# A change to a kernel

A Trainium2 kernel in raw Bass. Each change is traced through the code before it is run; then its result is given, and at the end why.

## The inputs

From the reference program:

~~~python
D_MODEL = 1024
BATCH = 1
SEQ = 128
DEPTH = 4
DEC_BATCH = 1
DEC_SEQ = 128
PAST_LEN = 128
GRID_W = 64
N_MIXERS = 3
N_POOL_LAYERS = (DEPTH + 2) // 3
N_ATTN_LAYERS = (DEPTH + 1) // 3
N_FOURIER_LAYERS = DEPTH // 3
POOL_WINDOWS = (2, 4, 8, 16)
POOL_GROUPS = 4
POOL_CH = D_MODEL // POOL_GROUPS
HEAD_DIM = 64
N_HEADS = D_MODEL // HEAD_DIM
WIN_ROWS = 8
WIN_COLS = 16
FOURIER_GROUPS = 4
N_EXPERTS = 16
N_EXPERT_GROUPS = 4
EXPERTS_PER_GROUP = N_EXPERTS // N_EXPERT_GROUPS
TOP_K = 2
D_EXPERT = 512
EPS = 1e-6
ATTN_SCALE = HEAD_DIM ** -0.5
kernel_name = 'hybrid_pool_natten_fourier_moe_dit_step'
_drawn_inputs = setup_inputs
def setup_inputs(seed: int = 0) -> dict:
    key = jax.random.key(seed)
    kk = jax.random.split(key, 24)
    D = D_MODEL
    def nrm(k, shape, s):
        return jax.random.normal(k, shape, jnp.float32) * s
    return {
        'x_prompt': nrm(kk[0], (BATCH, SEQ, D), 1.0),
        'x_sample': nrm(kk[1], (DEC_BATCH, DEC_SEQ, D), 1.0),
        'cache_k': nrm(kk[2], (DEC_BATCH, N_ATTN_LAYERS, PAST_LEN, N_HEADS, HEAD_DIM), 1.0),
        'cache_v': nrm(kk[3], (DEC_BATCH, N_ATTN_LAYERS, PAST_LEN, N_HEADS, HEAD_DIM), 1.0),
        'c': nrm(kk[4], (DEC_BATCH, D), 1.0),
        'c_ctx': nrm(kk[5], (D,), 1.0),
        'ada_w': nrm(kk[6], (DEPTH, D, 6 * D), 0.5 * D ** -0.5),
        'ada_b': nrm(kk[7], (DEPTH, 6 * D), 0.01),
        'norm1_g': 1.0 + nrm(kk[8], (DEPTH, D), 0.1),
        'norm2_g': 1.0 + nrm(kk[9], (DEPTH, D), 0.1),
        'pool_w': nrm(kk[10], (N_POOL_LAYERS, POOL_GROUPS, POOL_CH, POOL_CH), POOL_CH ** -0.5),
        'pool_scale': 1.0 + nrm(kk[11], (N_POOL_LAYERS, D), 0.1),
        'attn_wqkv': nrm(kk[12], (N_ATTN_LAYERS, D, 3 * D), D ** -0.5),
        'attn_wo': nrm(kk[13], (N_ATTN_LAYERS, D, D), D ** -0.5),
        'attn_rpb': nrm(kk[14], (N_ATTN_LAYERS, N_HEADS, 2 * WIN_ROWS - 1, 2 * WIN_COLS - 1), 0.1),
        'fourier_w': nrm(kk[15], (N_FOURIER_LAYERS, D, D), D ** -0.5),
        'router_w': nrm(kk[16], (D, N_EXPERTS), D ** -0.5),
        'router_b': nrm(kk[17], (N_EXPERTS,), 0.01),
        'moe_w_gate': nrm(kk[18], (DEPTH, N_EXPERTS, D, D_EXPERT), D ** -0.5),
        'moe_w_up': nrm(kk[19], (DEPTH, N_EXPERTS, D, D_EXPERT), D ** -0.5),
        'moe_w_down': nrm(kk[20], (DEPTH, N_EXPERTS, D_EXPERT, D), D_EXPERT ** -0.5),
        'final_norm_g': 1.0 + nrm(kk[21], (D,), 0.1),
    }
def setup_inputs(seed=0):
    import zlib
    import numpy as np
    out = dict(_drawn_inputs(seed))
    spreads = {}
    factors = {}
    for name, (base, spread) in spreads.items():
        noise = np.random.default_rng([zlib.crc32(name.encode()), seed]).standard_normal(out[name].shape)
        drawn = base * np.exp(spread * noise) if base else spread * noise
        out[name] = __import__('jax').numpy.asarray(drawn.astype(out[name].dtype))
    for name, factor in factors.items():
        out[name] = (out[name] * factor).astype(out[name].dtype)
    return out
~~~

## The kernel

This version passes the check below. Parts that the changes do not touch are left out, as marked.

~~~python
from contextlib import ExitStack
import numpy as np
import concourse.bass as bass
from concourse import mybir
F32 = mybir.dt.float32
F32R = mybir.dt.float32r
I32 = mybir.dt.int32
ALU = mybir.AluOpType
ACT = mybir.ActivationFunctionType
AX_X = mybir.AxisListType.X
P = 128
D = 1024
DB = D // P
SEQ = 128
NSEQ = 2
T = NSEQ * SEQ
DEPTH = 4
HEADS = 16
HD = 64
# ... lines 20 to 22 left out
NG = E // GROUP
F = 512
FB = F // P
SLOTS = 64
# ... lines 27 to 32 left out
KINDS = [l % 3 for l in range(DEPTH)]
HALF = D // 2
RING = 12
UNIT = 2048
THIRDS = 3
ADA_UNITS = DB
def ada_units(t):
    return [("ada", t, b) for b in range(ADA_UNITS)]
def matrix_units(name, c):
# ... lines 42 to 53 stand in the diff
    for kind, h in ([("gate", 0), ("up", 0), ("gate", 1), ("up", 1)] if block == "gu" else [("dn", 0), ("dn", 1)])
]
NU = len(GROUP_UNITS)
AT_IN_GROUP = {u: i for i, u in enumerate(GROUP_UNITS)}
LAYER_UNITS = NG * NU
UNIT_AT, EXPERTS_AT, FIRST_OF_LAYER = {}, [], []
_n = 0
for _l in range(DEPTH):
# ... lines 62 to 64 left out
        _n += 1
    EXPERTS_AT.append(_n)
# ... lines 67 to 78 stand in the diff
VALS = NSEQ * NG + NSEQ
def host_constants():
    i = np.arange(P)
    base = np.zeros((P, C_END), np.float32)
# ... lines 83 to 122 left out
def build(nc, x_prompt, x_sample, cache_k, cache_v, c, c_ctx, ada_w, ada_b, norm1_g, norm2_g, pool_w,
# ... lines 124 to 127 left out
    with ctx:
        def sb(name, shape, dt=F32, stack=ctx):
            return stack.enter_context(nc.sbuf_tensor(name, shape, dt))
        def sem(name):
            return ctx.enter_context(nc.semaphore(name))
        x = sb("x", [P, NSEQ, D])
        ring = sb("ring", [P, RING, UNIT])
        const = sb("const", [P, C_END])
        mods = sb("mods", [P, DEPTH, 6 * DB, NSEQ])
        amul = sb("amul", [P, DEPTH, 2, DB, NSEQ])
# ... lines 138 to 141 left out
        gb = sb("gb", [P, NSEQ, D])
        y = gb[:, 0, :].rearrange("p (s d) -> p s d", s=NSEQ)
        g2x = sb("g2x", [P, NSEQ, HALF])
        grow = sb("grow", [P, 2, 512])
# ... lines 146 to 169 left out
        ident = const[:, C_IDENT:C_IDENT + P]
# ... lines 171 to 174 left out
        before = const[:, C_BEFORE:C_BEFORE + 16]
# ... lines 176 to 179 left out
            hT = sb("hT", [P, DB, T], F32, moe)
            xh = sb("xh", [P, NSEQ, D], F32, moe)
# ... lines 182 to 193 left out
        with ExitStack() as at:
            sb("at_hT", [P, DB, T], F32, at)
            soft = sb("soft", [P, 2, 2, 3 * P], F32, at)
            pT = sb("pT", [P, 2, 2, 3 * P], F32, at)
            qT = sb("qT", [P, DB, T], F32, at)
            kT = sb("kT", [P, DB, T], F32, at)
            vtok = sb("vtok", [P, NSEQ, D], F32, at)
            ckT = sb("ckT", [P, DB, SEQ], F32, at)
            bias = sb("bias", [P, HEADS, P], F32, at)
            ck = sb("ck", [P, D], F32, at)
            cv = sb("cv", [P, D], F32, at)
# ... lines 205 to 209 left out
        with ExitStack() as pl:
            sb("pl_hT", [P, DB, T], F32, pl)
            sb("pl_xh", [P, NSEQ, D], F32, pl)
            ztok = sb("ztok", [P, 4, NSEQ, 256], F32, pl)
            sb("pl_experts", [P, 8 * D], F32, pl)
            kpool = sb("kpool", [P, 4, P], F32, pl)
            vrow = sb("vrow", [P, P], F32, pl)
            rpad = sb("rpad", [HEADS, 3, P], F32, pl)
# ... lines 218 to 224 stand in the diff
        part_sums = xh[:, 0, 0:T]
        oT, knew = hT, ck
        gain = hT[:, 0:4, :].rearrange("p b t -> p (b t)")
        ps = ctx.enter_context(nc.psum_tensor("ps", [P, 8, 512], F32))
# ... lines 229 to 243 left out
        s_mod = sem("s_mod")
        s_grow = sem("s_grow")
        s_bc1 = sem("s_bc1")
        s_gb = sem("s_gb")
        s_bc2 = sem("s_bc2")
        s_g2x = sem("s_g2x")
# ... lines 250 to 253 left out
        s_xha = sem("s_xha")
        s_xhd = sem("s_xhd")
        s_hp = sem("s_hp")
        s_ha = sem("s_ha")
        s_hd = sem("s_hd")
# ... lines 259 to 279 left out
        s_o = sem("s_o")
# ... lines 281 to 286 stand in the diff
        s_out0 = sem("s_out0")
# ... lines 288 to 321 left out
        CLOSES = [1, 3, 5, 7, 17, 19]
# ... lines 323 to 328 stand in the diff
        @block.sync
# ... lines 330 to 436 left out
        def _(ac):
# ... lines 438 to 451 left out
            def normed_rows(n, src):
# ... lines 453 to 457 left out
                for r in range(2):
                    nc.scalar.activation(xh[:, 0, r * HALF:(r + 1) * HALF], src[r], ACT.Copy, scale=rs[:, 0:1]).then_inc(s_xha, 1)
# ... lines 460 to 467 left out
            def new_rows():
                for r in range(2):
                    nc.scalar.activation(X_ROWS[r], SUMS[r], ACT.Copy).then_inc(s_xa, 1)
# ... lines 471 to 493 stand in the diff
                    ac.wait_ge(s_z, 3 * j + g + 1)
                    nc.scalar.activation(ztok[:, g, :, :].rearrange("p s n -> p (s n)"), ps[:, B_ACC + g, :],
                                         ACT.Copy).then_inc(s_za, 1)
# ... lines 497 to 501 left out
            def projected(l):
                for i in range(4):
                    ac.wait_ge(s_xr, XR_BEFORE[l] + i + 1)
                    cc, s = i // 2, i % 2
                    square(x[:, s, cc * HALF:(cc + 1) * HALF], s, cc, cc * HALF, HALF)
            def attention(l, base):
                def empty(i, dst, src):
                    nc.scalar.activation(dst, src, ACT.Copy).then_inc(s_ja, 1)
                def part(i):
                    return ps[:, job_bank(i), :].rearrange("p (d t) -> p d t", d=2)
                for i in (0, 2):
                    ac.wait_ge(s_job, JOB_DONE[i])
                    empty(i, qT[:, 2 * i:2 * i + 2, :], part(i))
# ... lines 515 to 521 stand in the diff
                for n in range(2):
                    ac.wait_ge(s_job, JOB_DONE[K_TURNS + n])
                    empty(K_TURNS + n, knew[:, n * 512:(n + 1) * 512], ps[:, job_bank(K_TURNS + n), :])
# ... lines 525 to 531 stand in the diff
                        for half, (a, b) in enumerate(((0, P), (P, 3 * P))):
# ... lines 533 to 536 left out
                def copy_turned(hp):
# ... lines 538 to 540 left out
                    nc.scalar.activation(pT[:, hp % 2, :, :], ps[:, 0:2, 0:3 * P], ACT.Copy).then_inc(s_pts, 1)
# ... lines 542 to 544 left out
                for hp in range(PAIRS):
                    if hp + 1 < PAIRS:
# ... lines 547 to 564 stand in the diff
                    ac.wait_ge(s_kv, 32)
                nc.scalar.preload_act_table(ACT.Sigmoid)
                def high(i):
                    ac.wait_ge(s_tok, 4 * l + i + 1)
                    m = (i % 2) * 64
                    nc.scalar.activation(h_hi[:, i // 2, :].rearrange("p (b m) -> p b m", b=DB)[:, :, m:m + 64],
                                         ps[:, TOKEN_BANKS[i], :].rearrange("p (m b) -> p b m", b=DB), ACT.Copy).then_inc(s_thi, 1)
# ... lines 572 to 614 left out
            for l in range(DEPTH):
# ... lines 616 to 619 left out
                    normed_rows(0, X_ROWS)
# ... lines 621 to 627 stand in the diff
                    mixer_pool(l)
                elif KINDS[l] == 1:
                    attention(l, base)
                else:
# ... lines 632 to 639 stand in the diff
                n = ac.value_load(rounds[0:1, l:l + 1], min_val=1, max_val=MAX_ROUNDS)
# ... lines 641 to 647 left out
        def _(v):
            links = [0]
            def link(ins):
                links[0] += 1
                ins.then_inc(s_link, 1)
# ... lines 653 to 673 left out
            def normed_rows():
                for r in range(2):
                    v.tensor_scalar(xh[:, 1, r * HALF:(r + 1) * HALF], X_ROWS[r], rs[:, 1:2], None, ALU.mult).then_inc(s_xhd, 1)
            def new_rows(l, base):
# ... lines 678 to 681 left out
                link(v.scalar_tensor_tensor(xh[:, 1, HALF:D], X_ROWS[1], 1.0, X_ROWS[1], ALU.mult, ALU.mult,
                                            accum_out=ssq[:, 1, 1:2]))
# ... lines 684 to 694 stand in the diff
            def ada_rows(t, l, base):
                v.wait_ge(s_used, used(UNIT_AT[("ada", t, ADA_UNITS - 1)], l, base))
                v.wait_ge(s_adab[t % 2], 64 * (t // 2 + 1))
                v.tensor_tensor(rows[:, :], ps[:, B_ADA, :], adabr[:, t % 2, :], ALU.add).then_inc(s_rows, 1)
                of, cc = t // THIRDS, t % THIRDS
                if cc > 0:
                    v.wait_ge(s_rows, t + 1)
                half = slice(0, 64) if cc == 1 else slice(64, 128)
                if cc == 1 and KINDS[of] == 0:
                    v.wait_ge(s_psr, 32 * (of // 3 + 1))
                    v.tensor_tensor(grow[half, of % 2, :], rows[half, :], psr[half, :], ALU.mult).then_inc(s_grow, 1)
                elif cc > 0:
                    v.tensor_copy(grow[half, of % 2, :], rows[half, :]).then_inc(s_grow, 1)
            def ada_mods(t):
                of, cc = t // THIRDS, t % THIRDS
                v.wait_ge(s_adat, t + 1)
                ins = v.tensor_copy(mods[:, of, cc * 16:(cc + 1) * 16, :].rearrange("p (j m) s -> p j m s", j=4),
                                    ps[:, B_ADA, :].rearrange("p (m j r) -> p j m r", m=4, j=4)[:, :, :, 0:NSEQ])
                if cc == 1:
                    ins.then_inc(s_mod, 1)
                else:
                    link(ins)
                    which = cc // 2
                    gain = vecs[:, 16 + which * 32 + of * DB:16 + which * 32 + (of + 1) * DB]
                    v.scalar_tensor_tensor(amul[:, of, which, :, :], mods[:, of, (1 + 3 * which) * DB:(2 + 3 * which) * DB, :], 1.0,
                                           gain.unsqueeze(2).to_broadcast([P, DB, NSEQ]), ALU.add, ALU.mult).then_inc(s_mod, 1)
            def add_piece(bank_piece, gate, piece):
                link(v.tensor_tensor(gate, bank_piece, gate, ALU.mult))
                v.tensor_tensor(piece, piece, gate, ALU.add).then_inc(s_xr, 1)
            def mixer_pool(l):
                j = l // 3
                v.wait_ge(s_z, 3 * j + 2)
                v.tensor_copy(ztok[:, 1, :, :].rearrange("p s n -> p (s n)"), ps[:, B_ACC + 1, :]).then_inc(s_zd, 1)
                v.wait_ge(s_used, used(UNIT_AT[("pool", j, 0)], l, bases[l]))
                v.tensor_copy(ztok[:, 3, :, :].rearrange("p s n -> p (s n)"), ps[:, B_ACC + 3, :]).then_inc(s_zd, 1)
            def pool_added(l):
                j = l // 3
                v.wait_ge(s_gb, 4 * (l + 1))
# ... lines 733 to 746 stand in the diff
                base = bases[l]
                def closed(i, dst, src, cc):
                    v.wait_ge(s_used, used(UNIT_AT[("qkv", cc, 1)], l, base))
# ... lines 750 to 760 stand in the diff
                for b in range(4):
# ... lines 762 to 771 stand in the diff
                    if hp >= 2:
                        v.wait_ge(s_pt2, hp - 1)
                    banks = ps[:, 4 + 2 * par:6 + 2 * par, 0:3 * P]
# ... lines 775 to 780 left out
                    v.tensor_scalar(mstat[:, par, 1, :], mstat[:, par, 0, :], -1.0, None, ALU.mult).then_inc(s_max, 1)
                def normalise(hp):
# ... lines 783 to 785 left out
                    for half, (a, b) in enumerate(((0, P), (P, 3 * P))):
                        r = mstat[:, par, 0, half:4:2].unsqueeze(2).to_broadcast([P, 2, b - a])
                        ins = v.tensor_tensor(soft[:, par, :, a:b], soft[:, par, :, a:b], r, ALU.mult)
                    ins.then_inc(s_prob, 1)
                def copy_output(hp):
                    v.wait_ge(s_o, hp + 1)
                    v.tensor_copy(oT[:, hp, :], ps[:, 2, 0:T]).then_inc(s_os, 1)
# ... lines 793 to 795 left out
                for hp in range(PAIRS):
# ... lines 797 to 799 left out
                        copy_output(hp - 1)
# ... lines 801 to 815 stand in the diff
            def low(l, i):
# ... lines 817 to 822 left out
            def router(l):
                v.wait_ge(s_part, l + 1)
                v.tensor_copy(part_sums, ps[:, B_PART, 0:T]).then_inc(s_sums, 1)
# ... lines 826 to 831 left out
                at = 0
                for i in range(3):
                    m = 3 - i
                    ins = v.tensor_tensor(r_pair[:, :, at:at + m], sel[:, :, i:i + 1].to_broadcast([P, NSEQ * NG, m]),
# ... lines 836 to 864 left out
            def after_first_places(l):
# ... lines 866 to 869 left out
                for s in range(NSEQ):
                    ins = v.tensor_scalar(gx[:, :, s, :], r_w[:, s, :].rearrange("p (g e) -> p g e", g=NG),
                                          r_den[:, s:s + 1], None, ALU.mult)
                ins.then_inc(s_gx, 1)
            def rounds_of(l):
# ... lines 875 to 881 left out
                v.tensor_scalar(rounds[:, l:l + 1], r_cnt[:, 4:5], 1.0, None, ALU.add).then_inc(s_rounds, 1)
                v.wait_ge(s_rounds, l + 1)
            bases = [0]
            for l in range(DEPTH):
                base = bases[l]
                if l == 0:
                    norm_chain(0)
                    normed_rows()
                    ada_rows(0, 0, 0)
                    ada_mods(0)
                else:
# ... lines 893 to 907 stand in the diff
                    fourier(l)
                norm_chain(2 * l + 1)
                normed_rows()
# ... lines 911 to 921 stand in the diff
                def onehots(group, count):
# ... lines 923 to 982 left out
            for s in range(NSEQ):
                for r in range(2):
                    cols = slice(r * HALF, (r + 1) * HALF)
                    src = ps[:, B_ACC + r, :] if s == 0 else x[:, s, cols]
                    v.scalar_tensor_tensor(x[:, s, cols], src, rs[:, s:s + 1], gain[:, cols],
                                           ALU.mult, ALU.mult).then_inc(s_yo, 1)
        @block.tensor
        def _(pe):
# ... lines 991 to 993 left out
            def ada(t, a, b, l, base):
                if a == 0 and t > 0:
                    pe.wait_ge(s_mod, t)
                for i in range(a, b):
                    w = unit(UNIT_AT[("ada", t, i)], l, base)
                    for j in range(4):
# ... lines 1000 to 1005 stand in the diff
                    mm = pe.transpose(ps[:, B_ADA, m * P:(m + 1) * P], rows[:, m * P:(m + 1) * P], ident)
                mm.then_inc(s_adat, 1)
            def normed(n):
                for j in range(4):
# ... lines 1010 to 1040 stand in the diff
                sums_out(l)
                w = unit(UNIT_AT[("pool", j, 0)], l, base).rearrange("p (g b d) -> p g b d", g=4, b=2)
# ... lines 1043 to 1048 left out
            def pool_tokens(l):
                j = l // 3
                pe.wait_ge(s_kc, 16 if j == 0 else 48)
                for g in range(4):
                    if g % 2 == 0:
# ... lines 1054 to 1066 stand in the diff
                                mm = pe.matmul(ps[:, banks[2 * cc + s], :], src[:, 4 * h + b, s * SEQ:(s + 1) * SEQ],
# ... lines 1068 to 1072 left out
            def attention(l, base):
# ... lines 1074 to 1082 left out
                def by_channel(i, cc):
                    w = [unit(UNIT_AT[("qkv", cc, h)], l, base) for h in range(2)]
                    for n in range(2):
                        room(i + n)
                        for d in range(2):
                            for b in range(DB):
                                at = (b % 4) * 512 + (2 * n + d) * P
# ... lines 1090 to 1095 left out
                def by_token(i, cc):
                    w = [unit(UNIT_AT[("qkv", cc, h)], l, base) for h in range(2)]
                    for s in range(NSEQ):
                        room(i + s)
                        for b in range(DB):
                            at = (b % 4) * 512
# ... lines 1102 to 1105 left out
                        else:
# ... lines 1107 to 1119 stand in the diff
                for b in range(4):
                    room(FLIPS + b)
                    pe.matmul(ps[:, job_bank(FLIPS + b), :], kattn[:, 1, :], flat[:, b * 512:(b + 1) * 512],
# ... lines 1123 to 1130 left out
                for n in range(2):
                    room(K_TURNS + n)
# ... lines 1133 to 1160 stand in the diff
                        for i in range(3):
                            mm = pe.transpose(ps[:, e, i * P:(i + 1) * P], soft[:, hp % 2, e, i * P:(i + 1) * P], ident)
                    mm.then_inc(s_pt2, 1)
                def attend(hp):
# ... lines 1165 to 1177 stand in the diff
                for hp in range(PAIRS):
                    turn(hp)
# ... lines 1180 to 1222 stand in the diff
            def router(l, base):
                whole_h(2 * l + 1)
# ... lines 1225 to 1261 left out
                if l == 0:
                    ada(3, 4, ADA_UNITS, l, base)
                    ada_turn(3)
                    pe.wait_ge(s_mod, 4)
                pe.wait_ge(s_tlo, 4 * l + 4)
            pe.wait_ge(s_vec_in, 16 * N_VECTOR_LOADS)
            pe.transpose(ps[:, 0, 0:80], vrow[0:80, :], ident[0:80, 0:80]).then_inc(s_vt, 1)
            pe.wait_ge(s_cact, 1)
            base = 0
            for l in range(DEPTH):
                if l == 0:
# ... lines 1273 to 1301 stand in the diff
                    ada_turn(10)
                router(l, base)
                def group(it, g, first):
# ... lines 1305 to 1307 left out
                    at = EXPERTS_AT[l]
# ... lines 1309 to 1416 left out
                n = pe.value_load(rounds[0:1, l:l + 1], min_val=1, max_val=MAX_ROUNDS)
# ... lines 1418 to 1424 stand in the diff
_OUTS = [((1, 128, 1024), "float32"), ((1, 128, 1024), "float32"),
# ... lines 1426 to 1444 left out
~~~

## The check

Each version is built for the chip and then run in the instruction-level simulator with its race detector on. The run must end, and the outputs must be finite and agree with the reference within bounds. A version can fail by a data race, a semaphore race, a deadlock, NaN or inf, wrong values, a read of memory that it has not written, or a refusal by the build. The simulator fills memory that was never written with NaN and refuses most reads of bytes that still belong to an earlier tile. The race detector takes semaphore waits and drains, with what follows from them, as order. Queue order serves between TensorE's matmuls and transposes, except in the row-tile case below; on another engine it does not order a compute instruction's write after an earlier compute instruction's read, whatever the distance. It also counts as data races, when nothing orders them, two engines on one PSUM bank and 32-partition quadrant, reads included; two matmuls from different row tiles of one tiling mode into one bank and quadrant; and two Pool instructions in which different Q7 cores both read or both write the same 16 partitions, the cores being counted from each operand's start partition. A wait on an engine's compute instruction covers its earlier compute instructions. Most reads of SBUF or PSUM bytes last written under another tensor's name are refused, padding included.

## Change 1, to the kernel above

~~~diff
--- before.py
+++ after.py
@@ -42,12 +42,13 @@
     return [(name, c, h) for h in range(2)]
 BEFORE_EXPERTS = [
     ada_units(0) + [("pool", 0, 0)] + ada_units(1) + ada_units(2) + ada_units(3),
-    matrix_units("qkv", 0) + ada_units(4)[:4] + matrix_units("qkv", 1) + ada_units(4)[4:] + matrix_units("qkv", 2)
-    + matrix_units("qkv", 3) + ada_units(5) + matrix_units("qkv", 4) + matrix_units("qkv", 5)
-    + ada_units(6) + ada_units(7) + ada_units(8) + matrix_units("wo", 0) + matrix_units("wo", 1),
+    ada_units(4) + [u for c in range(6) for u in matrix_units("qkv", c)]
+    + ada_units(5) + ada_units(6) + ada_units(7) + ada_units(8)[:4]
+    + matrix_units("wo", 0) + matrix_units("wo", 1) + ada_units(8)[4:],
     ada_units(9) + matrix_units("four", 0) + ada_units(10)[:4] + matrix_units("four", 1) + ada_units(10)[4:],
-    [("pool", 1, 0)] + ada_units(11),
+    ada_units(11) + [("pool", 1, 0)],
 ]
+FILLS = {1: (4, [0, 2, 6, 8]), 2: (9, [0, 2, 5, 5]), 3: (11, [0, 2, 6, 8])}
 GROUP_UNITS = [
     (kind, e, h)
     for block, e in (("gu", 0), ("gu", 1), ("dn", 0), ("gu", 2), ("dn", 1), ("gu", 3), ("dn", 2), ("dn", 3))
@@ -67,12 +68,14 @@
     _n += LAYER_UNITS
 B_GU, B_T, B_Y, B_G, B_ACC = 0, 1, 2, 3, 4
 B_ADA = B_G
-HT_BANKS = [0, B_ACC]
+HT_BANKS = [[0, 1, 2, 0], [B_ACC, B_ACC + 1, B_ACC + 2, B_ACC + 3]]
 B_PART, B_LOG, TOKEN_BANKS = 0, B_Y, [B_ACC, B_ACC + 1, B_ACC + 2, B_T]
 JOB_BANKS = [0, 4, 5, 6, 7]
+GATE_BANKS = [[(0, 1, 2), (0, 1, 1)], [(0, 1, 6), (0, 1, 7)], [(0, 1, 2), (0, 1, 2)], [(0, 1, 2), (0, 1, 2)]]
 SQUARES = [2, 8, 3, 4, 3, 4, 3, 8, 3]
 SQUARES_BY = [sum(SQUARES[:n + 1]) for n in range(2 * DEPTH + 1)]
 PIECES = [1, 4, 2, 2, 2, 2, 2, 4, 2]
+TURNED_BEFORE = [n - (n > 4) for n in range(2 * DEPTH)]
 GROWN_BY = {3 * l + c: 2 * l + c for l in range(DEPTH) for c in (1, 2)}
 C_IDENT, C_TRI, C_ONES, C_IOTA, C_SEL = 0, 128, 256, 384, 512
 C_LIMITS, C_BEFORE, C_THRESH, C_PARTS, C_END = 1024, 1027, 1043, 1083, 1099
@@ -218,7 +221,7 @@
         with ExitStack() as fr:
             sb("fr_hT", [P, DB, T], F32, fr)
             sb("fr_xh", [P, NSEQ, D], F32, fr)
-            ftok = sb("ftok", [P, NSEQ, 4, 512], F32, fr)
+            fsum = sb("fsum", [P, 2, DB, T], F32, fr)
             fT = sb("fT", [P, DB, T], F32, fr)
             sb("fr_experts", [P, 4 * D], F32, fr)
             kfour = sb("kfour", [P, 2 * P + 1024], F32, fr)
@@ -281,6 +284,7 @@
         s_os = sem("s_os")
         s_f1 = sem("s_f1")
         s_f1a = sem("s_f1a")
+        s_f1s = sem("s_f1s")
         s_f1d = sem("s_f1d")
         s_f2 = sem("s_f2")
         s_f2a = sem("s_f2a")
@@ -323,6 +327,7 @@
         JOB_DONE = [sum(1 for k in range(i + 1) if k not in CLOSES) for i in range(len(JOBS))]
         FLIPS, CK_TURNS, K_TURNS, V_JOBS = 8, 12, 14, 16
         XR_BEFORE = [0, 4, 8, 12]
+        SPECTRUM_BANKS = [6, 7, 4, 5]
         def job_bank(i):
             return JOB_BANKS[i % len(JOB_BANKS)]
         block = ctx.enter_context(nc.Block())
@@ -471,23 +476,27 @@
             def modulated(l, which, n):
                 ac.wait_ge(s_mod, 3 * l + (1 if which == 0 else 3))
                 for j in (0, 2):
-                    ac.wait_ge(s_hp, 4 * n + j + 1)
+                    ac.wait_ge(s_hp, 4 * TURNED_BEFORE[n] + j + 1)
                     for b in (2 * j, 2 * j + 1):
                         for s in range(NSEQ):
                             at = (b % 2) * T + s * SEQ
-                            ins = nc.scalar.activation(hT[:, b, s * SEQ:(s + 1) * SEQ], ps[:, HT_BANKS[n % 2] + j, at:at + SEQ],
+                            ins = nc.scalar.activation(hT[:, b, s * SEQ:(s + 1) * SEQ], ps[:, HT_BANKS[n % 2][j], at:at + SEQ],
                                                        ACT.Identity, scale=amul[:, l, which, b, s:s + 1],
                                                        bias=mods[:, l, 3 * which * DB + b, s:s + 1])
                     ins.then_inc(s_ha, 1)
+            def first_gate_rows(l, s):
+                for j in range(2):
+                    ac.wait_ge(s_bc1, 4 * l + 2 * s + j + 1)
+                    nc.scalar.activation(gb[:, s, j * HALF:(j + 1) * HALF], ps[:, GATE_BANKS[l][s][j], :],
+                                         ACT.Copy).then_inc(s_gb, 1)
+            def second_gate_row(l, s):
+                ac.wait_ge(s_bc2, 2 * l + s + 1)
+                nc.scalar.activation(g2x[:, s, :], ps[:, GATE_BANKS[l][s][2], :], ACT.Copy).then_inc(s_g2x, 1)
             def gate_rows(l):
-                for i in range(4):
-                    ac.wait_ge(s_bc1, 4 * l + i + 1)
-                    nc.scalar.activation(gb[:, i // 2, (i % 2) * HALF:(i % 2 + 1) * HALF], ps[:, 1 + i % 2, :],
-                                         ACT.Copy).then_inc(s_gb, 1)
-            def second_gate_rows(l):
                 for s in range(NSEQ):
-                    ac.wait_ge(s_bc2, 2 * l + s + 1)
-                    nc.scalar.activation(g2x[:, s, :], ps[:, 1 + s, :], ACT.Copy).then_inc(s_g2x, 1)
+                    first_gate_rows(l, s)
+                    if l > 0:
+                        second_gate_row(l, s)
             def mixer_pool(l):
                 j = l // 3
                 for g in (0, 2):
@@ -515,7 +524,6 @@
                 for i in (4, 6):
                     ac.wait_ge(s_job, JOB_DONE[i])
                     empty(i, kT[:, 2 * (i - 4):2 * (i - 4) + 2, :], part(i))
-                gate_rows(l)
                 for n in range(2):
                     ac.wait_ge(s_job, JOB_DONE[CK_TURNS + n])
                     empty(CK_TURNS + n, ckT[:, 4 * n:4 * n + 4, :].rearrange("p d t -> p (d t)"), ps[:, job_bank(CK_TURNS + n), :])
@@ -525,7 +533,6 @@
                 for cc in range(2):
                     ac.wait_ge(s_job, JOB_DONE[V_JOBS + 2 * cc])
                     empty(V_JOBS + 2 * cc, vtok[:, 0, cc * 512:(cc + 1) * 512], ps[:, job_bank(V_JOBS + 2 * cc), :])
-                second_gate_rows(l)
                 def exps(hp):
                     ac.wait_ge(s_max, hp + 1)
                     for e in range(2):
@@ -547,18 +554,24 @@
                         copy_turned(hp + 1)
                     if hp + 2 < PAIRS:
                         exps(hp + 2)
+                gate_rows(l)
                 nc.scalar.preload_act_table(ACT.Sqrt)
                 projected(l)
+            def token_sums(l):
+                ac.wait_ge(s_mod, 3 * l + 1)
+                for b in range(0, DB, 2):
+                    ac.wait_ge(s_f1, b + 1)
+                    for s in range(NSEQ):
+                        ins = nc.scalar.activation(fsum[:, :, b, s * SEQ:(s + 1) * SEQ],
+                                                   ps[:, b % 3, s * T:(s + 1) * T].rearrange("p (i n) -> p i n", i=2),
+                                                   ACT.Copy, scale=amul[:, l, 0, b, s:s + 1])
+                    ins.then_inc(s_f1a, 1)
             def fourier(l):
-                for i in range(0, 8, 2):
-                    ac.wait_ge(s_f1, i + 1)
-                    nc.scalar.activation(ftok[:, i // 4, i % 4, :], ps[:, job_bank(i), :], ACT.Copy).then_inc(s_f1a, 1)
-                gate_rows(l)
-                second_gate_rows(l)
                 for g in range(4):
                     ac.wait_ge(s_f2, g + 1)
-                    nc.scalar.activation(fT[:, 2 * g:2 * g + 2, :], ps[:, job_bank(8 + g), :].rearrange("p (d t) -> p d t", d=2),
+                    nc.scalar.activation(fT[:, 2 * g:2 * g + 2, :], ps[:, SPECTRUM_BANKS[g], :].rearrange("p (d t) -> p d t", d=2),
                                          ACT.Copy).then_inc(s_f2a, 1)
+                gate_rows(l)
                 projected(l)
             def router(l):
                 if KINDS[l] == 1:
@@ -621,7 +634,10 @@
                 else:
                     squares_of_sums(l, base)
                     normed_rows(2 * l, SUMS)
-                modulated(l, 0, 2 * l)
+                if KINDS[l] == 2:
+                    token_sums(l)
+                else:
+                    modulated(l, 0, 2 * l)
                 if l > 0:
                     new_rows()
                 if KINDS[l] == 0:
@@ -632,8 +648,9 @@
                     fourier(l)
                 normed_rows(2 * l + 1, X_ROWS)
                 modulated(l, 1, 2 * l + 1)
-                if KINDS[l] == 0:
-                    second_gate_rows(l)
+                if l == 0:
+                    for s in range(NSEQ):
+                        second_gate_row(l, s)
                 router(l)
                 group(l, ac.snap(base + 0), True)
                 ac.wait_ge(s_rounds, l + 1)
@@ -684,11 +701,11 @@
             def modulated(l, which, n):
                 v.wait_ge(s_mod, 3 * l + (1 if which == 0 else 3))
                 for j in (1, 3):
-                    v.wait_ge(s_hp, 4 * n + j + 1)
+                    v.wait_ge(s_hp, 4 * TURNED_BEFORE[n] + j + 1)
                     for b in (2 * j, 2 * j + 1):
                         for s in range(NSEQ):
                             at = (b % 2) * T + s * SEQ
-                            ins = v.tensor_scalar(hT[:, b, s * SEQ:(s + 1) * SEQ], ps[:, HT_BANKS[n % 2] + j, at:at + SEQ],
+                            ins = v.tensor_scalar(hT[:, b, s * SEQ:(s + 1) * SEQ], ps[:, HT_BANKS[n % 2][j], at:at + SEQ],
                                                   amul[:, l, which, b, s:s + 1], mods[:, l, 3 * which * DB + b, s:s + 1],
                                                   ALU.mult, ALU.add)
                     ins.then_inc(s_hd, 1)
@@ -733,14 +750,15 @@
                 for g in range(4):
                     v.wait_ge(s_pm, 4 * j + g + 1)
                     cols = slice(g * 256, (g + 1) * 256)
-                    add_piece(ps[:, (0, 4, 5, 6)[g], :].rearrange("p (s n) -> p s n", s=NSEQ), gb[:, :, cols],
+                    add_piece(ps[:, B_ACC + g, :].rearrange("p (s n) -> p s n", s=NSEQ), gb[:, :, cols],
                               x[:, :, cols])
             def projected(l, name, done_before, banks):
-                v.wait_ge(s_gb, 4 * (l + 1))
                 for cc in range(2):
                     cols = slice(cc * HALF, (cc + 1) * HALF)
+                    v.wait_ge(s_gb, 4 * l + 2)
                     v.wait_ge(s_out0, done_before + cc + 1)
                     add_piece(ps[:, banks[2 * cc], :], gb[:, 0, cols], x[:, 0, cols])
+                    v.wait_ge(s_gb, 4 * l + 4)
                     v.wait_ge(s_used, used(UNIT_AT[(name, cc, 1)], l, bases[l]))
                     add_piece(ps[:, banks[2 * cc + 1], :], gb[:, 1, cols], x[:, 1, cols])
             def attention(l):
@@ -750,11 +768,11 @@
                     v.tensor_copy(dst, src).then_inc(s_jd, 1)
                 def part(i):
                     return ps[:, job_bank(i), :].rearrange("p (d t) -> p d t", d=2)
+                ada_rows(4, l, base)
                 closed(1, qT[:, 2:4, :], part(1), 0)
+                ada_mods(4)
                 closed(3, qT[:, 6:8, :], part(3), 1)
-                ada_rows(4, l, base)
                 closed(5, kT[:, 2:4, :], part(5), 2)
-                ada_mods(4)
                 closed(7, kT[:, 6:8, :], part(7), 3)
                 v.wait_ge(s_ck, 48)
                 mask = kattn[:, 0, :].unsqueeze(1).to_broadcast([P, 4, P])
@@ -762,10 +780,8 @@
                     v.wait_ge(s_job, JOB_DONE[FLIPS + b])
                     v.tensor_tensor(bias[:, 4 * b:4 * b + 4, :], ps[:, job_bank(FLIPS + b), :].rearrange("p (h k) -> p h k", h=4),
                                     mask, ALU.add).then_inc(s_jd, 1)
-                ada_rows(5, l, base)
                 closed(17, vtok[:, 1, 0:512], ps[:, job_bank(17), :], 4)
                 closed(19, vtok[:, 1, 512:1024], ps[:, job_bank(19), :], 5)
-                ada_mods(5)
                 def scale_bias_max(hp):
                     par = hp % 2
                     v.wait_ge(s_sc, hp + 1)
@@ -801,15 +817,26 @@
                     if hp + 2 < PAIRS:
                         scale_bias_max(hp + 2)
                     if hp in (2, 4, 6):
-                        ada_mods(5 + hp // 2)
+                        ada_mods(4 + hp // 2)
                     if hp in (1, 3, 5):
-                        ada_rows(6 + hp // 2, l, base)
+                        ada_rows(5 + hp // 2, l, base)
                 copy_output(PAIRS - 1)
                 projected(l, "wo", 0, (4, 5, 6, 7))
+            def token_sums(l):
+                v.wait_ge(s_mod, 3 * l + 1)
+                for b in range(1, DB, 2):
+                    v.wait_ge(s_f1, b + 1)
+                    for s in range(NSEQ):
+                        ins = v.tensor_scalar(fsum[:, :, b, s * SEQ:(s + 1) * SEQ],
+                                              ps[:, b % 3, s * T:(s + 1) * T].rearrange("p (i n) -> p i n", i=2),
+                                              amul[:, l, 0, b, s:s + 1], None, ALU.mult)
+                    ins.then_inc(s_f1d, 1)
+                    if b % 4 == 3:
+                        v.wait_ge(s_f1a, (b + 1) // 2)
+                        v.wait_ge(s_f1d, (b + 1) // 2)
+                        first = fsum[:, 0, b - 3:b + 1, :].rearrange("p b (s n) -> p b s n", s=NSEQ)[:, :, :, 0]
+                        v.scalar_tensor_tensor(first, mods[:, l, b - 3:b + 1, :], SEQ ** 0.5, first, ALU.mult, ALU.add).then_inc(s_f1s, 1)
             def fourier(l):
-                for i in range(1, 8, 2):
-                    v.wait_ge(s_f1, i + 1)
-                    v.tensor_copy(ftok[:, i // 4, i % 4, :], ps[:, job_bank(i), :]).then_inc(s_f1d, 1)
                 ada_rows(9, l, bases[l])
                 ada_mods(9)
                 projected(l, "four", 2, (4, 5, 6, 7))
@@ -893,15 +920,18 @@
                     new_rows(l, base)
                     norm_chain(2 * l)
                     normed_rows()
-                modulated(l, 0, 2 * l)
+                if KINDS[l] == 2:
+                    token_sums(l)
+                else:
+                    modulated(l, 0, 2 * l)
                 if KINDS[l] == 0:
+                    if l == 3:
+                        ada_rows(11, l, base)
                     mixer_pool(l)
                     if l == 0:
                         ada_rows(1, 0, 0)
                         ada_mods(1)
                     pool_added(l)
-                    if l == 3:
-                        ada_rows(11, l, base)
                 elif KINDS[l] == 1:
                     attention(l)
                 else:
@@ -911,11 +941,15 @@
                 if l == 0:
                     ada_rows(2, 0, 0)
                     ada_mods(2)
+                if l == 1:
+                    ada_rows(8, l, base)
                 if l == 2:
                     ada_rows(10, l, base)
                 if l == 3:
                     ada_mods(11)
                 modulated(l, 1, 2 * l + 1)
+                if l == 1:
+                    ada_mods(8)
                 if l == 2:
                     ada_mods(10)
                 router(l)
@@ -1000,6 +1034,9 @@
                         mm = pe.matmul(ps[32 * j:32 * (j + 1), B_ADA, :], cact[:, i, :], w[:, j * 512:(j + 1) * 512],
                                        start=(i == 0), stop=(i == ADA_UNITS - 1))
                     mm.then_inc(s_used, 1)
+            def fill(l, part, base):
+                t, ends = FILLS[l]
+                ada(t, ends[part], ends[part + 1], l, base)
             def ada_turn(t):
                 pe.wait_ge(s_rows, t + 1)
                 for m in range(4):
@@ -1010,31 +1047,39 @@
                     if j % 2 == 0:
                         pe.wait_ge(s_xha, 2 * n + j // 2 + 1)
                         pe.wait_ge(s_xhd, 2 * n + j // 2 + 1)
+                    if n % 2 == 0 and j == 3:
+                        pe.wait_ge(s_ha, 2 * TURNED_BEFORE[n] + 1)
                     for b in (2 * j, 2 * j + 1):
                         for s in range(NSEQ):
                             at = (b % 2) * T + s * SEQ
-                            mm = pe.transpose(ps[:, HT_BANKS[n % 2] + j, at:at + SEQ], xh[:, s, b * P:(b + 1) * P], ident)
+                            mm = pe.transpose(ps[:, HT_BANKS[n % 2][j], at:at + SEQ], xh[:, s, b * P:(b + 1) * P], ident)
                     mm.then_inc(s_hp, 1)
             def sums_out(l):
                 if l > 0:
                     pe.wait_ge(s_xa, 2 * l)
                     pe.wait_ge(s_xd, 2 * l)
             def whole_h(n):
-                pe.wait_ge(s_ha, 2 * n + 2)
-                pe.wait_ge(s_hd, 2 * n + 2)
-            def first_gates(l):
+                pe.wait_ge(s_ha, 2 * TURNED_BEFORE[n] + 2)
+                pe.wait_ge(s_hd, 2 * TURNED_BEFORE[n] + 2)
+            def first_gates(l, s):
                 pe.wait_ge(s_grow, GROWN_BY[3 * l + 1])
-                for i in range(4):
-                    if i >= 2:
-                        pe.wait_ge(s_gb, 4 * l + i - 1)
-                    pe.matmul(ps[:, 1 + i % 2, :], const[0:64, C_SEL + i * P:C_SEL + (i + 1) * P], grow[0:64, l % 2, :],
+                if s == 1:
+                    pe.wait_ge(s_gb, 4 * l + 2)
+                for j in range(2):
+                    at = C_SEL + (2 * s + j) * P
+                    pe.matmul(ps[:, GATE_BANKS[l][s][j], :], const[32 * j:32 * (j + 1), at:at + P], grow[32 * j:32 * (j + 1), l % 2, :],
                               start=True, stop=True).then_inc(s_bc1, 1)
-            def second_gates(l):
+            def second_gates(l, s):
                 pe.wait_ge(s_grow, GROWN_BY[3 * l + 2])
-                pe.wait_ge(s_gb, 4 * l + 4)
-                for s in range(NSEQ):
-                    pe.matmul(ps[:, 1 + s, :], const[64:128, C_SEL + s * P:C_SEL + (s + 1) * P], grow[64:128, l % 2, :],
-                              start=True, stop=True).then_inc(s_bc2, 1)
+                if l == 0:
+                    pe.wait_ge(s_gb, 4)
+                elif s == 1:
+                    pe.wait_ge(s_g2x, 2 * l + 1)
+                pe.matmul(ps[:, GATE_BANKS[l][s][2], :], const[64:128, C_SEL + s * P:C_SEL + (s + 1) * P], grow[64:128, l % 2, :],
+                          start=True, stop=True).then_inc(s_bc2, 1)
+            def gates(l, s):
+                first_gates(l, s)
+                second_gates(l, s)
             def mixer_pool(l, base):
                 j = l // 3
                 whole_h(2 * l)
@@ -1054,13 +1099,17 @@
                         pe.wait_ge(s_za, 2 * j + g // 2 + 1)
                     else:
                         pe.wait_ge(s_zd, 2 * j + g // 2 + 1)
-                    pe.matmul(ps[:, (0, 4, 5, 6)[g], :], kpool[:, g, :], ztok[:, g, :, :].rearrange("p s n -> p (s n)"),
+                    pe.matmul(ps[:, B_ACC + g, :], kpool[:, g, :], ztok[:, g, :, :].rearrange("p s n -> p (s n)"),
                               start=True, stop=True).then_inc(s_pm, 1)
             def project(l, base, name, src, banks, between=None):
                 for cc in range(2):
                     if cc == 1 and between is not None:
                         between()
                     for s in range(NSEQ):
+                        if (cc, s) == (0, 1):
+                            gates(l, 1)
+                        if cc == 1 and banks[2 * cc + s] == GATE_BANKS[l][s][2]:
+                            pe.wait_ge(s_g2x, 2 * l + s + 1)
                         for h in range(2):
                             w = unit(UNIT_AT[(name, cc, h)], l, base)
                             for b in range(4):
@@ -1107,13 +1156,10 @@
                             mm.then_inc(s_used, 2)
                 whole_h(2 * l)
                 by_channel(0, 0)
-                ada(4, 0, 4, l, base)
+                ada_turn(4)
                 by_channel(2, 1)
-                ada(4, 4, ADA_UNITS, l, base)
                 by_channel(4, 2)
-                ada_turn(4)
                 by_channel(6, 3)
-                first_gates(l)
                 pe.wait_ge(s_ck, 48)
                 pe.wait_ge(s_bias, 16 * 6)
                 flat = braw[:, :, :].rearrange("p h k -> p (h k)")
@@ -1133,28 +1179,21 @@
                     for i in range(4):
                         mm = pe.transpose(ps[:, job_bank(K_TURNS + n), i * P:(i + 1) * P], kT[:, 4 * n + i, 0:SEQ], ident)
                     mm.then_inc(s_job, 1)
-                ada(5, 0, ADA_UNITS, l, base)
                 by_token(16, 4)
                 by_token(18, 5)
-                ada_turn(5)
-                second_gates(l)
                 pe.wait_ge(s_ja, EMPTIED_BY[-1][0])
                 pe.wait_ge(s_jd, EMPTIED_BY[-1][1])
                 def scores(hp):
                     if hp >= 2:
                         pe.wait_ge(s_max, hp - 1)
-                    for e in range(2):
-                        part = slice(e * HD, (e + 1) * HD)
-                        bank = ps[:, 4 + 2 * (hp % 2) + e, :]
-                        q_ctx, q_lat = qT[part, hp, 0:SEQ], qT[part, hp, SEQ:T]
-                        pe.matmul(bank[:, 0:P], q_ctx, kT[part, hp, 0:SEQ], start=True, stop=True)
-                        pe.matmul(bank[:, P:2 * P], q_lat, kT[part, hp, SEQ:T], start=True, stop=True)
-                        mm = pe.matmul(bank[:, 2 * P:3 * P], q_lat, ckT[part, hp, :], start=True, stop=True)
+                    for i, (q, keys) in enumerate(((qT[:, hp, 0:SEQ], kT[:, hp, 0:SEQ]), (qT[:, hp, SEQ:T], kT[:, hp, SEQ:T]),
+                                                   (qT[:, hp, SEQ:T], ckT[:, hp, :]))):
+                        for e in range(2):
+                            part = slice(e * HD, (e + 1) * HD)
+                            mm = pe.matmul(ps[:, 4 + 2 * (hp % 2) + e, i * P:(i + 1) * P], q[part], keys[part], start=True, stop=True)
                     mm.then_inc(s_sc, 1)
                 def turn(hp):
                     pe.wait_ge(s_prob, hp + 1)
-                    if hp == 0:
-                        pe.wait_ge(s_g2x, 2 * l + 2)
                     if hp >= 1:
                         pe.wait_ge(s_pts, hp)
                     for e in range(2):
@@ -1165,13 +1204,11 @@
                     pe.wait_ge(s_pts, hp + 1)
                     if hp >= 1:
                         pe.wait_ge(s_os, hp)
-                    for e in range(2):
-                        cols = slice((2 * hp + e) * HD, (2 * hp + e + 1) * HD)
-                        out = ps[e * HD:(e + 1) * HD, 2, :]
-                        p = pT[:, hp % 2, e, :]
-                        pe.matmul(out[:, 0:SEQ], vtok[:, 0, cols], p[:, 0:P], start=True, stop=True)
-                        pe.matmul(out[:, SEQ:T], vtok[:, 1, cols], p[:, P:2 * P], start=True, stop=False)
-                        mm = pe.matmul(out[:, SEQ:T], cv[:, cols], p[:, 2 * P:3 * P], start=False, stop=True)
+                    for i, (at, values) in enumerate(((0, vtok[:, 0, :]), (SEQ, vtok[:, 1, :]), (SEQ, cv[:, :]))):
+                        for e in range(2):
+                            cols = slice((2 * hp + e) * HD, (2 * hp + e + 1) * HD)
+                            mm = pe.matmul(ps[e * HD:(e + 1) * HD, 2, at:at + SEQ], values[:, cols], pT[:, hp % 2, e, i * P:(i + 1) * P],
+                                           start=(i < 2), stop=(i != 1))
                     mm.then_inc(s_o, 1)
                 scores(0)
                 scores(1)
@@ -1180,43 +1217,50 @@
                     if hp + 2 < PAIRS:
                         scores(hp + 2)
                     if hp in (2, 4, 6):
-                        ada_turn(5 + hp // 2)
+                        ada_turn(4 + hp // 2)
                     if hp < 6:
-                        ada(6 + hp // 2, 4 * (hp % 2), 4 * (hp % 2) + 4, l, base)
+                        ada(5 + hp // 2, 4 * (hp % 2), 4 * (hp % 2) + 4, l, base)
+                    if hp == 7:
+                        ada(8, 0, 4, l, base)
                     attend(hp)
+                gates(l, 0)
                 pe.wait_ge(s_os, PAIRS)
                 project(l, base, "wo", oT, (4, 5, 6, 7))
+                ada(8, 4, ADA_UNITS, l, base)
             def fourier(l, base):
-                whole_h(2 * l)
+                n = 2 * l
                 pe.wait_ge(s_kc, 32)
+                for b in range(DB):
+                    if b % 4 == 0:
+                        pe.wait_ge(s_xha, 2 * n + b // 4 + 1)
+                        pe.wait_ge(s_xhd, 2 * n + b // 4 + 1)
+                    if b >= 3:
+                        if b % 2:
+                            pe.wait_ge(s_f1a, (b - 3) // 2 + 1)
+                        else:
+                            pe.wait_ge(s_f1d, (b - 3) // 2 + 1)
+                    for s in range(NSEQ):
+                        mm = pe.matmul(ps[:, b % 3, s * T:(s + 1) * T], xh[:, s, b * P:(b + 1) * P], kfour[:, 0:2 * P],
+                                       start=True, stop=True)
+                    mm.then_inc(s_f1, 1)
                 chan = kfour[:, 2 * P:].rearrange("p (b n) -> p b n", b=2)
-                for i in range(8):
-                    s, g = i // 4, i % 4
-                    if i >= 5:
-                        if (i - 5) % 2 == 0:
-                            pe.wait_ge(s_f1a, (i - 5) // 2 + 1)
-                        else:
-                            pe.wait_ge(s_f1d, (i - 5) // 2 + 1)
-                    for b in range(2):
-                        mm = pe.matmul(ps[:, job_bank(i), :], hT[:, 2 * g + b, s * SEQ:(s + 1) * SEQ], chan[:, b, :],
-                                       start=(b == 0), stop=(b == 1))
-                    mm.then_inc(s_f1, 1)
-                    if i == 0:
-                        sums_out(l)
-                    ada(9, i, i + 1, l, base)
-                first_gates(l)
-                second_gates(l)
-                ada_turn(9)
-                pe.wait_ge(s_f1a, 4)
-                pe.wait_ge(s_f1d, 4)
+                sums_out(l)
+                ada(9, 5, ADA_UNITS, l, base)
+                pe.wait_ge(s_f1s, 1)
                 for g in range(4):
+                    if g == 2:
+                        pe.wait_ge(s_f1s, 2)
                     for d in range(2):
-                        for s in range(NSEQ):
-                            out = ps[:, job_bank(8 + g), (2 * d + s) * SEQ:(2 * d + s + 1) * SEQ]
-                            pe.matmul(out, ftok[:, s, g, d * P:(d + 1) * P], kfour[:, 0:P], start=True, stop=False)
-                            mm = pe.matmul(out, ftok[:, s, g, 256 + d * P:256 + (d + 1) * P], kfour[:, P:2 * P],
-                                           start=False, stop=True)
-                    mm.then_inc(s_f2, 1)
+                        for i in range(2):
+                            for b in range(2):
+                                mm = pe.matmul(ps[:, SPECTRUM_BANKS[g], d * T:(d + 1) * T],
+                                               chan[:, b, i * 256 + d * P:i * 256 + (d + 1) * P], fsum[:, i, 2 * g + b, :],
+                                               start=(i == 0 and b == 0), stop=(i == 1 and b == 1))
+                        if d == 1:
+                            mm.then_inc(s_f2, 1)
+                    if g == 2:
+                        ada_turn(9)
+                gates(l, 0)
                 pe.wait_ge(s_f2a, 4)
                 project(l, base, "four", fT, (4, 5, 6, 7), lambda: ada(10, 0, 4, l, base))
                 ada(10, 4, ADA_UNITS, l, base)
@@ -1273,29 +1317,34 @@
                     ada(0, 0, ADA_UNITS, 0, 0)
                     ada_turn(0)
                     pe.wait_ge(s_mod, 1)
-                normed(2 * l)
+                if KINDS[l] != 2:
+                    normed(2 * l)
+                if l > 0:
+                    fill(l, 2, base)
                 if KINDS[l] == 0:
                     mixer_pool(l, base)
                     if l == 0:
                         pool_tokens(l)
                         ada(1, 0, ADA_UNITS, l, base)
                         ada_turn(1)
-                        first_gates(l)
+                        first_gates(l, 0)
+                        first_gates(l, 1)
                         ada(2, 0, 4, l, base)
                         normed(2 * l + 1)
                         ada(2, 4, ADA_UNITS, l, base)
-                        second_gates(l)
+                        second_gates(l, 0)
+                        second_gates(l, 1)
                         ada_turn(2)
                     else:
-                        first_gates(l)
+                        gates(l, 0)
                         pool_tokens(l)
-                        ada(11, 0, ADA_UNITS, l, base)
-                        second_gates(l)
+                        gates(l, 1)
                         ada_turn(11)
                         normed(2 * l + 1)
                 elif KINDS[l] == 1:
                     attention(l, base)
                     normed(2 * l + 1)
+                    ada_turn(8)
                 else:
                     fourier(l, base)
                     normed(2 * l + 1)
@@ -1418,7 +1467,11 @@
                 with pe.Fori(1, n * NG) as k:
                     combine = group(pe.snap(base + k), pe.snap(k & (NG - 1)), False)
                 base = pe.snap(base + n * NG)
+                if l + 1 < DEPTH:
+                    fill(l + 1, 0, base)
                 combine(GROUP - 1, pe.snap(base * 8), 1)
+                if l + 1 < DEPTH:
+                    fill(l + 1, 1, base)
 _INS = ["x_prompt", "x_sample", "cache_k", "cache_v", "c", "c_ctx", "ada_w", "ada_b", "norm1_g", "norm2_g", "pool_w",
         "pool_scale", "attn_wqkv", "attn_wo", "attn_rpb", "fourier_w", "router_w", "router_b", "moe_w_gate", "moe_w_up",
         "moe_w_down", "final_norm_g"]
~~~

### Trace

1. Hunks in order.
   - `BEFORE_EXPERTS` reorders the units and `FILLS` is new.
   - `HT_BANKS`, `GATE_BANKS` and `TURNED_BEFORE` are tables of banks and counts.
   - `ftok` becomes `fsum` [P,2,DB,T]. `s_f1s` and `SPECTRUM_BANKS` are new.
   - ACT: `modulated`, the gate rows, `token_sums`, `fourier`, and the place of `gate_rows(l)`.
   - DVE: `modulated`, `pool_added` banks, `projected` waits, the places of `ada_rows`/`ada_mods`, `token_sums`.
   - PE: `fill`, `normed`, `whole_h`, the gates (K=32 pieces), pool banks, `project`, attention order, the new Fourier, and fills around the last `combine`.

2. Unit order, since `used` counts assume it. Layer 1 list: ada4, qkv 0..5, ada5, 6, 7, ada8[:4], wo, ada8[4:]. PE order: fills 0-2, 2-6 and 6-8 of ada4; `by_channel`/`by_token`; hp 0..5 gives `ada(5+hp//2,...)`, that is 5,5,6,6,7,7; hp 7 gives `ada(8,0,4)`; then wo and `ada(8,4,8)`. They match. Layer 2: fills 0-2, 2-5, 5-5 (empty), then `ada(9, 5, ADA_UNITS)`, four0, ada10[:4], four1, the rest. Layer 3: ada11, then pool. All agree.

3. Does an ada piece wait on something later? `ada` with a==0 waits `s_mod` ≥ t.
   - t=4 needs `ada_mods(3)`, already waited in layer 0's router.
   - t=5 at hp 0 needs `ada_mods(4)`, after `ada_turn(4)`.
   - t=6 at hp 2 needs `ada_mods(5)`. DVE does it at hp 2 from the `ada_turn(5)` that PE issued just before; DVE's earlier work there needs scores(4) and attend(1), both issued.
   - t=8 at hp 7 needs `ada_mods(7)`, done at hp 6.
   - t=9 needs `ada_mods(8)`, placed before DVE's `router(1)`. t=11 needs `ada_mods(10)`.
   
   No cycle shows.

4. `rows` and `grow`. Each `ada_rows(t)` waits for ada t's last unit, which PE issues after `ada_turn(t-1)`, so the earlier transposes have read `rows`. `s_grow` order is t=1,2,4,5,7,8,10,11, giving 1..8. Layer 1's gates wait 3 and 4, layer 2's 5 and 6, layer 3's 7 and 8. `ada_rows(8)` writes `grow[64:128, 0]`, last read in layer 0. `ada_rows(11)` now precedes `mixer_pool` on DVE, so `gates(3,0)` can be met.

5. Bank 3 now holds an open ada sum across `combine` and `normed`. Even n uses banks 0,1,2,0, so bank 3 is untouched. For j=3 the reuse of bank 0 has `pe.wait_ge(s_ha, 2 * TURNED_BEFORE[n] + 1)`, which is ACT's j=0 group. ACT needs only j=0's transposes for it, so PE cannot lock. Whether the last `combine` writes `B_G`, or an engine still reads `B_G` at the first fill, lies in left-out lines.

6. Counts after skipping n=4: `TURNED_BEFORE` = 0,1,2,3,4,4,5,6. For n=5, `s_hp` goes 17..20 and `whole_h(5)` waits 10; n=0..3 give 8 and n=5 gives two more. For n=6 the wait is 12. Good. `s_xha`/`s_xhd` still advance for n=4 because `normed_rows` is kept. Hidden sync lines might use `s_hp`; nothing printed does.

7. Fourier stage one. Output is [channel, 256] per s from `xh` and `kfour[:, 0:2 * P]`, in columns s*256; one bank holds both s. Reuse: b=3 waits `s_f1a` 1 (b=0), b=4 `s_f1d` 1 (b=1), b=5 `s_f1a` 2 (b=2), b=6 `s_f1d` 2 (b=3), b=7 `s_f1a` 3 (b=4). All right. `sums_out` comes after the loop, and the loop writes only banks 0..2, so ACT's later `new_rows` does not block it.

8. Values. (xh·a + shift) summed over tokens with cosine gives a·sum plus shift at frequency 0 only, times the row sum, taken as `SEQ ** 0.5`. That fits cosines scaled by 128^-0.5; the constant's lines are left out. The sine sum is zero. `first` is [P,4,2], and so is `mods[:, l, b - 3:b + 1, :]`. Waits at b=3 are 2 and 2, at b=7 4 and 4, so the in-place add follows both engines' writes.

9. Stage two. `chan[:, b, i*256+d*P...]` has M=128 and `fsum[:, i, 2*g+b, :]` has N=256. Cosine pairs with cosine as before. d=0 closes before d=1's start clears the bits. The Trainium skill's PSUM page says only bits are cleared, so d=0's data stay. g 0,1 read blocks 0..3 after `s_f1s` 1; g 2,3 after 2. Banks 6,7,4,5 follow `sums_out`. `fT`'s layout matches (d t).

10. Gates. A K=32 slice at partition 0 or 32 is a legal row tile. `grow` row 32j+s holds chunk j, which the old index i=2s+j also chose. j=0 goes to bank 0 and j=1 to bank 1, so the two row tiles never share a bank. s=1 waits `s_gb` 4l+2. Bank 2 for layers 2 and 3 waits `s_g2x` 2l+1. Layer 0's bank 1 changes from row tile 32 to 64 only after `s_gb` 4.

11. Does `gates(1,0)` collide with pair 7? Banks 0,1 were read by `copy_turned(7)`, waited through `s_pts` 8 in `attend(7)`. Bank 6 had scores(7), e=0, from row tile 0, and now takes row tile 64. DVE's read came before `s_prob` 8, waited in `turn(7)`, so the pair is ordered. `copy_output(7)` reads bank 2, which layer 1's gates avoid. `project` waits `s_g2x` 3 before bank 6 and 4 before bank 7. Clean.

12. Project against ACT and DVE: `gates(l, 1)` at (0,1) needs ACT's first half row, which follows only `gates(l, 0)`. DVE waits `s_gb` 4l+2 and then 4l+4. It writes `gb[:, 0]` while ACT writes `gb[:, 1]`, which are disjoint.

13. Scores: e alternates row tiles 0 and 64, into banks 4+2(hp%2)+e, so each bank keeps one row tile. Attend: e=0 and e=1 write partitions 0-63 and 64-127, different quadrants, so the open sums of i=1 survive each other's start; i=2 has start False. The last matmul's increment covers the earlier ones, since the TensorE page has matmuls complete in order.

14. Pool: bank 4+g is rewritten only after `s_za`/`s_zd` for that same g. In layer 0 `normed(1)` reaches banks 4..7 after the norm chain, past all `add_piece` reads. Router writes to banks 1 and 2 after layer 0's second gates rest on left-out waits; that pair of banks is the same as before.

15. Space: `fsum` is 4096 words, as `ftok` was. Its first writer waits for `s_f1`, after PE's earlier reads of that region.

16. Weighing: no printed line fails. The riskiest new access is ada4/9/11 accumulating in bank 3 across the last `combine`; on the printed side the `s_mod` wait and the even-n banks 0,1,2,0 close it. The residue is hidden lines. The forecast is a pass.

Verdict before the run: it passes the check (chance of passing: 77 in 100).

### Result

The version passed the check. It also gave the right result on a Trainium2 chip.

## Why change 1 passed

A near version deadlocked:

~~~text
DeadlockException: Deadlock detected!
simulate(): machine quiescent with 19 timeline(s) still parked — deadlock:
  Core 0: DVE waits for PE, PE waits for ACT, ACT waits for DVE.
  The program has branches, so an instruction said to be still to come may never run.
  Core 0: DVE is stuck at I-3350 (TensorCopy, kernel.py:728): s_adat (Sem125) is 2 and must be >= 3. PE I-5251 (Matmult, kernel.py:1043) would add 1, but comes 4 instructions after I-5246, where PE is stuck; 9 more instructions would add to it.
[cut]
~~~

From that version to this one:

~~~diff
--- before.py
+++ after.py
@@ -72,5 +72,5 @@
 B_PART, B_LOG, TOKEN_BANKS = 0, B_Y, [B_ACC, B_ACC + 1, B_ACC + 2, B_T]
 JOB_BANKS = [0, 4, 5, 6, 7]
-GATE_BANKS = [[(0, 1, 6), (0, 1, 7)] if kind == 1 else [(0, 1, 2), (0, 1, 2)] for kind in KINDS]
+GATE_BANKS = [[(0, 1, 2), (0, 1, 1)], [(0, 1, 6), (0, 1, 7)], [(0, 1, 2), (0, 1, 2)], [(0, 1, 2), (0, 1, 2)]]
 SQUARES = [2, 8, 3, 4, 3, 4, 3, 8, 3]
 SQUARES_BY = [sum(SQUARES[:n + 1]) for n in range(2 * DEPTH + 1)]
@@ -1072,5 +1072,7 @@
             def second_gates(l, s):
                 pe.wait_ge(s_grow, GROWN_BY[3 * l + 2])
-                if s == 1:
+                if l == 0:
+                    pe.wait_ge(s_gb, 4)
+                elif s == 1:
                     pe.wait_ge(s_g2x, 2 * l + 1)
                 pe.matmul(ps[:, GATE_BANKS[l][s][2], :], const[64:128, C_SEL + s * P:C_SEL + (s + 1) * P], grow[64:128, l % 2, :],
~~~

The easiest place to break is layer 0. PE issues `second_gates(l, 0)` and `second_gates(l, 1)` before `ada_turn(2)`. ACT copies those rows out only after `modulated(l, 1, 2 * l + 1)`, which waits for `s_mod` 3. That count comes from DVE's `ada_mods(2)`, which waits for `s_adat` 3, raised by `ada_turn(2)`. So no second gate of layer 0 may wait for `s_g2x`.

In the near version the s = 1 call waited for `s_g2x` 1. That closes the reported ring: DVE on PE, PE on ACT, ACT on DVE. The message prints DVE at `s_adat` 2, needing 3. That PE was held at the `s_g2x` wait and ACT at `s_mod` is likely, since those lines of the message are cut.

Here `if l == 0: pe.wait_ge(s_gb, 4)` replaces the wait. ACT's four first-row copies need only `s_bc1` 1 to 4, which PE raises earlier. `GATE_BANKS[0]` gives the second gates banks 2 and 1. Bank 1's last first-gate row has been read by `s_gb` 4, and the two outputs share no bank, so neither needs the other emptied. The waits come from the code; the need to part readers, and row tiles of one tiling mode, in one bank and quadrant is in the skill's PSUM page. The old kernel was safe through `pe.wait_ge(s_gb, 4 * l + 4)` and banks `1 + s`.

The trace in hindsight. The forecast was right, but its decisive place was closed on one side only. Step 10 closes the bank side with "only after `s_gb` 4". No step follows `s_g2x`, `s_mod` 3 and `s_adat` 3 around layer 0. Step 3 looked for cycles only among the ada pieces.

Step 12 is false in "which follows only `gates(l, 0)`": ACT reaches `gate_rows(l)` after its pair copies in layer 1 and after `s_f2` 4 in layer 2. It also omits that `gates(l, 1)` waits for `s_g2x` 2l+1. PE issues all of these producers first, so the conclusion stands.

Steps 5, 8 and 14 rested on left-out lines: bank 3 around `combine`, the cosine scale, and the router's banks. The passing run settles them for the simulator, and the chip gave the right result.

To carry over. When gate copies on one engine are held behind a later norm, follow each new semaphore wait on the issuing engine through that copy's own earlier waits, separately for the layer whose order differs. There, give the outputs separate banks and wait on the copies that can already finish.
